# Hybrid layer: state space, gated linear and differential attention, then gated feed-forward

A Trainium2 kernel in Tile, and a series of changes to it. Each change is traced through the code, then its result is given.

The kernel holds activations as feature blocks of 128 partitions by T = 256 token columns and streams the packed weights in chunks of eight 128 × 128 blocks through `wraw`; for every chunk but `H_LR`, ScalarE writes a high part `wh` and VectorE the remainder `wl`, both in `wsp`. For each block of a kind "a" job, `run` issues three float32r matmuls (high by high, high by low, low by high) into one PSUM bank taken from `self.g`, and an evacuation generator from `evac` later reads that bank and drops it. The generators are stepped by `tick` while the program is built; the `done` keys and the `Slots` free lists fix the order in which instructions are written, and the semaphores follow from the tile accesses. The feed-forward runs 43 hidden blocks in two parts of 22 and 21, and both parts' down sums are added into the residual stream in `hslot(j)` by `ev_downA` and `ev_downB`. `add_ss` sums squares through a ones matmul, and the last loop scales `h3` by `self.rr` and stores it to `out`.

## The inputs

The reference program's inputs, by name, type and shape:

~~~text
x: float32 [1, 256, 2048]
norm_mix_w: float32 [1, 2048]
w_in: float32 [1, 2048, 13328]
ssm_a_re: float32 [1, 64, 64]
ssm_a_im: float32 [1, 64, 64]
ssm_log_dt: float32 [1, 64]
ssm_b_re: float32 [1, 64, 64, 16]
ssm_b_im: float32 [1, 64, 64, 16]
ssm_c_re: float32 [1, 64, 16, 64]
ssm_c_im: float32 [1, 64, 16, 64]
ssm_d: float32 [1, 1024]
ssm_w_glu: float32 [1, 1024, 4096]
gla_w_gate: float32 [1, 16, 512]
gla_b_gate: float32 [1, 512]
gla_norm_w: float32 [1, 256]
gla_w_br: float32 [1, 1024, 2048]
diff_lam_q1: float32 [1, 128]
diff_lam_k1: float32 [1, 128]
diff_lam_q2: float32 [1, 128]
diff_lam_k2: float32 [1, 128]
diff_norm_w: float32 [1, 256]
diff_w_br: float32 [1, 1024, 2048]
w_out: float32 [1, 2048, 2048]
norm_ffn_w: float32 [1, 2048]
ffn_w_up: float32 [1, 2048, 11008]
ffn_conv_w: float32 [1, 3, 11008]
ffn_conv_b: float32 [1, 11008]
ffn_w_down: float32 [1, 5504, 2048]
norm_final_w: float32 [2048]
~~~

## The kernel

This version passes the check below. Parts that the changes do not touch are left out, as marked.

~~~python
from contextlib import ExitStack
import concourse.bass as bass
import concourse.tile as tile
from concourse import mybir
from concourse._compat import with_exitstack
F32 = mybir.dt.float32
F32R = mybir.dt.float32r
I32 = mybir.dt.int32
AF = mybir.ActivationFunctionType
ALU = mybir.AluOpType
AX = mybir.AxisListType
P = 128
T = 256
D_MODEL = 2048
KD = D_MODEL // P
NU = 8
HEADS = 4
NF = 43
NFA = 22
EPS = 1e-6
LAM_INIT = 0.8 - 0.6
HB = 8
HW = HB * P
AHEAD = 3
SOFT = 1
NBLOCKS = (
    NU * KD + HB + HEADS * (KD * 2 + KD * 2 + 2 * KD) + HEADS * (4 * KD + 2 * KD)
    + 16 * (KD + NU) + 16 * (KD + NU) + 16 * KD + 32 * NU + 16 * KD + 86 * KD + 16 * NF
)
NHALF = NBLOCKS // HB
H_LR = NU * KD // HB
C_WMIX, C_WFFN, C_WFIN = 0, 16, 32
C_GNW, C_DNW, C_GLAB, C_SSMD, C_LAM = 48, 50, 52, 56, 64
C_CONVW, C_CONVB = 68, 326
C_ARE, C_AIM, C_LDT = 412, 444, 476
C_ID, C_ONES, C_MASK, C_CROSS = 508, 636, 764, 892
NCONST = 956
S_U8, S_HD, S_KC, S_M, S_TMP, S_W8, S_B, S_CT, S_DD, S_KT, S_XS = 0, 2048, 4096, 5120, 6144, 6656, 7680, 7808, 8064, 8192, 8320
S_HP, S_Y, S_TG, S_C = 6656, 7168, 7680, 9728
S_END = 9856
N_POOL = 9
N_RES = 20
N_EVP = 6
AR_N = S_END + (N_POOL + N_EVP + N_RES) * T
class Slots:
    def __init__(self, aps, slow=False):
        self.aps, self.slow, self.late = aps, slow, []
        self.free = list(range(len(aps)))
        self.back = {}
    def take(self, n):
        if len(self.free) < n:
            return None
        got, self.free = self.free[:n], self.free[n:]
        return got
def grab(pool, n=1):
    while True:
        got = pool.take(n)
        if got is not None:
            return [(pool, i, pool.aps[i]) for i in got]
        yield None
def drop(*slots):
    for pool, i, _ in slots:
        assert i not in pool.free
        if i in pool.back:
            home, k = pool.back.pop(i)
            home.free.append(k)
        elif pool.slow:
            pool.late.append(i)
        else:
            pool.free.append(i)
def give(pool, *slots):
    for _, _, ap in slots:
        pool.free.append(len(pool.aps))
        pool.aps.append(ap)
class Builder:
    SLACK = 1300
    def __init__(self, ctx, tc, wpk, xT, cst, smask, wg, dtab, bpk, cpk, cup, dpk, out):
        self.tc, self.nc = tc, tc.nc
        self.wpk, self.xT, self.cst_d = wpk, xT, cst
        self.smask_d, self.wg_d, self.dtab_d, self.bpk, self.cpk, self.cup, self.dpk, self.out = smask, wg, dtab, bpk, cpk, cup, dpk, out
        self.t = dict(pe=0.0, dve=0.0, act=0.0, pool=0.0)
        self.evs, self.bgs, self.s5 = [], [], []
        self.done = set()
        self.stalls, self.urgent = [], set()
        self.dep = 0
        sb = ctx.enter_context(tc.tile_pool(name="sb", bufs=1))
        ps = ctx.enter_context(tc.tile_pool(name="ps", bufs=1, space=bass.MemoryType.PSUM))
        dr = ctx.enter_context(tc.tile_pool(name="dr", bufs=1, space=bass.MemoryType.DRAM))
        self.wraw = ctx.enter_context(tc.tile_pool(name="wraw", bufs=4))
        self.wsp = ctx.enter_context(tc.tile_pool(name="wsp", bufs=4))
        self.ar = sb.tile([P, AR_N], F32, name="ar")
        self.hlx = sb.tile([P, KD * 2 * T], F32R, name="hlx")
        self.hlm = sb.tile([P, KD * 2 * T], F32R, name="hlm")
        self.hlz = sb.tile([P, NU * 2 * T], F32R, name="hlz")
        self.c = sb.tile([P, NCONST], F32, name="cst")
        self.misc = sb.tile([P, 560], F32, name="misc")
        self.uscr = dr.tile([NU * P, T], F32, name="uscr")
        self.zscr = dr.tile([NU * P, T], F32, name="zscr")
        banks = [ps.tile([P, 512], F32, name=f"bank{i}") for i in range(8)]
        self.g = Slots(banks[0:6])
        self.mm_ = Slots(banks[6:8], True)
        self.sps, self.ops_ = Slots(banks[3:5], True), Slots(banks[5:6], True)
        self.sps.free, self.ops_.free = [], []
        self.lent = {}
        ar = self.ar
        self.pool = Slots([ar[:, S_END + i * T:S_END + (i + 1) * T] for i in range(N_POOL)])
        o = S_END + N_POOL * T
        self.evp = Slots([ar[:, o + i * T:o + (i + 1) * T] for i in range(N_EVP)])
        o += N_EVP * T
        self.rp = Slots([ar[:, o + i * T:o + (i + 1) * T] for i in range(N_RES)])
        self.xraw = ar[:, 0:KD * T]
        m = self.misc
        self.eps, self.one, self.neps, self.neglam, self.dnw = m[:, 0:1], m[:, 1:2], m[:, 2:3], m[:, 3:4], m[:, 4:6]
        self.r0c = m[:, 6:8]
        self.dl = m[:, 8:40]
        self.small = m[:, 40:64]
        self.tiny = m[:, 544:560]
        self.s5c = m[:, 64:544]
        self.ident = self.c[:, C_ID:C_ID + P]
        self.ones = self.c[:, C_ONES:C_ONES + P]
    def _n(self, ap):
        n = 1
        for s in ap.shape[1:]:
            n *= s
        return n
    def mm(self, out, lhsT, rhs, start, stop, r=False):
        n = self._n(rhs)
        self.t["pe"] += n / 2.4 if r else max(64, n) * 4 / 2.4
        return self.nc.tensor.matmul(out, lhsT, rhs, start=start, stop=stop)
    def tr(self, out, in_):
        self.t["pe"] += 107
        return self.nc.tensor.transpose(out, in_, self.ident)
    def act(self, out, in_, func, **kw):
        self.t["act"] += 130 + max(self._n(out), self._n(in_)) / 1.25
        return self.nc.scalar.activation(out, in_, func, **kw)
    def tt(self, out, a, b, op, eng="dve"):
        n = self._n(out)
        if eng == "dve":
            self.t["dve"] += (n + 65) / 0.96 + self.dep
            return self.nc.vector.tensor_tensor(out=out, in0=a, in1=b, op=op)
        else:
            self.t["pool"] += 130 + n * 2.15
            return self.nc.gpsimd.tensor_tensor(out=out, in0=a, in1=b, op=op)
    def stt(self, out, a, s, b, op0, op1):
        self.t["dve"] += (self._n(out) + 65) / 0.96 + self.dep
        return self.nc.vector.scalar_tensor_tensor(out=out, in0=a, scalar=s, in1=b, op0=op0, op1=op1)
    def ts(self, out, a, s1, op0, s2=None, op1=None):
        self.t["dve"] += (self._n(out) / 2 + 65) / 0.96 + self.dep
        if op1 is None:
            return self.nc.vector.tensor_scalar(out=out, in0=a, scalar1=s1, scalar2=None, op0=op0)
        else:
            return self.nc.vector.tensor_scalar(out=out, in0=a, scalar1=s1, scalar2=s2, op0=op0, op1=op1)
    def step(self, gens, g):
        try:
            return next(g)
        except StopIteration:
            gens.remove(g)
            return None
    def tick(self, force=False):
        for p in (self.mm_, self.sps, self.ops_):
            p.free, p.late = p.free + p.late, []
        for g in list(self.evs):
            n = 40 if g in self.urgent else 1
            while n and g in self.evs:
                n -= self.step(self.evs, g) is not SOFT
        base = self.t["pe"]
        for e in ("dve", "act", "pool"):
# ... lines 168 to 172 left out
        self.dep = 60 if "par" in self.done else 130
        while late and not force and max(self.t["dve"], self.t["act"]) < base + self.SLACK:
            late = [g for g in late if self.step(self.s5, g) is SOFT]
        self.dep = 0
# ... lines 177 to 179 left out
    def where(self):
        def deep(g):
            while g.gi_yieldfrom is not None and hasattr(g.gi_yieldfrom, "gi_frame"):
                g = g.gi_yieldfrom
                yield f"{g.gi_code.co_name}:{g.gi_frame.f_lineno if g.gi_frame else None}"
        fr = [len(p.free) for p in (self.pool, self.rp, self.evp, self.g, self.mm_, self.sps, self.ops_)]
        return fr, [(g.gi_code.co_name, g.gi_frame.f_lineno, list(deep(g))) for g in self.evs + self.bgs + self.s5]
    def need(self, key, why=""):
        n = 0
        while key not in self.done:
            self.tick(force=2 if key[0] in "sz" else 1)
            n += 1
            assert n < 1000, (key, self.h, self.where())
        if n:
            self.stalls.append((key, n, self.h))
    def wait(self, key):
        while key not in self.done:
            yield None
    def load(self, h):
        if h >= NHALF:
            return
        r = self.wraw.tile([P, HW], F32, tag="raw", name=f"raw{h}")
        if h < 2:
            for i in range(4):
                w = HW // 4
                self.nc.sync.dma_start(r[:, i * w:(i + 1) * w], self.wpk[h][:, i * w:(i + 1) * w])
        else:
            self.nc.sync.dma_start(r, self.wpk[h])
        self.raw[h] = r
    def split(self, h):
        if h >= NHALF:
            return
        r = self.raw.pop(h)
        wh = self.wsp.tile([P, HW], F32R, tag="wh", name=f"wh{h}")
        wl = None if h == H_LR else self.wsp.tile([P, HW], F32R, tag="wl", name=f"wl{h}")
        n = 2 if h < 2 else 1
        w = HW // n
        if h == H_LR:
            wh = wh.bitcast(F32)
            o, i = (a[:, 0:32 * KD].rearrange("p (k c) -> p k c", c=32) for a in (wh, r))
            self.tt(o, i, self.c[:, C_WMIX:C_WMIX + KD].unsqueeze(2).to_broadcast([P, KD, 32]), ALU.mult)
            n = 0
        for i in range(n):
            s = slice(i * w, (i + 1) * w)
            self.act(wh[:, s], r[:, s], AF.Copy)
            self.tt(wl[:, s], r[:, s], wh[:, s], ALU.subtract)
        self.wt[h] = (wh, wl)
        self.load(h + 4)
        if h == 1:
            self.load_x(3)
        if h == 3:
            self.nc.sync.dma_start(self.c[:, C_CONVW:NCONST], self.cst_d[:, C_CONVW:NCONST])
    def hilo(self, dst, src, scale=None):
        if scale is None:
            self.act(dst[:, 0:T], src, AF.Copy)
        else:
            self.act(dst[:, 0:T], src, AF.Identity, scale=scale)
    def lopart(self, dst, src, scale=None):
        if scale is None:
            self.tt(dst[:, T:2 * T], src, dst[:, 0:T], ALU.subtract)
        else:
            self.stt(dst[:, T:2 * T], src, scale, dst[:, 0:T], ALU.mult, ALU.subtract)
    def rstd(self, bank, scale, y0, a, far=False):
        self.act(y0, bank, AF.Abs_reciprocal_sqrt, scale=scale, bias=self.eps)
        yield None
        if far:
            yield None
        self.stt(a, y0, -0.5 * scale, y0, ALU.mult, ALU.mult)
        yield SOFT
        self.stt(a, bank, EPS / scale, a, ALU.add, ALU.mult)
        yield SOFT
        self.stt(y0, a, 1.5, y0, ALU.add, ALU.mult)
        yield None
    def slot(self, arena, k):
        return arena[:, k * 2 * T:(k + 1) * 2 * T]
    def job(self, xs, evac, kind="a", keys=None, hot=False):
        self.run([(xs, evac, kind, keys)], [(0, i) for i in range(len(xs))], (0,) if hot else ())
    def pair(self, a, b, cut):
        n = len(a[0])
        self.run([a[:2] + ("a", a[2]), b[:2] + ("a", b[2])],
                 [(t, i) for r in (range(cut), range(cut, n)) for t in range(2) for i in r])
    def run(self, tiles, order, hot=()):
        ps = [None] * len(tiles)
        seen = set()
        for t, i in order:
            xs, evac, kind, keys = tiles[t]
            nb = len(xs)
            per = 2 if kind == "b" else 1
            if ps[t] is None:
                n = 0
                while not self.g.free:
                    self.tick(force=1)
                    n += 1
                    assert n < 200, ("no bank", self.h, self.where())
                if n:
                    self.stalls.append(("bank", n, self.h))
                ps[t] = [(self.g, e, self.g.aps[e]) for e in self.g.take(1)]
            if keys is not None:
                self.need(keys[i])
            h = self.b // HB
            if self.b % HB == 0 and h not in seen:
                seen.add(h)
                self.h = h
                self.split(h + AHEAD)
                if h in (1, 3):
                    self.split_x(2 + h // 2)
            wh, wl = self.wt[h]
            c = (self.b % HB) * P
            x = xs[i]
            st, en = i == 0, i == nb - 1
            if kind == "t":
                r = slice(32 * (i % 4), 32 * (i % 4) + 32)
                self.mm(ps[t][0][2][r, 0:T], wh[:, 32 * i:32 * i + 32], x, i < 4, i >= nb - 4)
                per = HB if en else 0
            elif kind == "a":
                bank = ps[t][0][2]
                xh, xl = x[:, 0:T], x[:, T:2 * T]
                self.mm(bank[:, 0:T], wh[:, c:c + P], xh, st, False, True)
                self.mm(bank[:, 0:T], wh[:, c:c + P], xl, False, False, True)
                self.mm(bank[:, 0:T], wl[:, c:c + P], xh, False, en, True)
            else:
                for k in range(2):
                    bank = ps[t][0][2][:, k * T:(k + 1) * T]
                    xh, xl = x[:, k * P:(k + 1) * P], x[:, T + k * P:T + (k + 1) * P]
                    self.mm(bank, xh, wh[:, c:c + 2 * P], st and k == 0, False, True)
                    self.mm(bank, xl, wh[:, c:c + 2 * P], False, False, True)
                    self.mm(bank, xh, wl[:, c:c + 2 * P], False, en and k == 1, True)
            self.b += per
            if per and self.b % HB == 0:
                self.wt.pop(h)
                self.tick()
            if en:
                g = evac(ps[t])
                self.evs.append(g)
                if t in hot:
                    self.urgent.add(g)
    def start(self):
        nc = self.nc
        self.raw, self.wt, self.b, self.h = {}, {}, 0, 0
        G = 4 * T
        xd = self.xT.rearrange("p k t -> p (k t)")
        self.load_x = lambda g: nc.sync.dma_start(self.xraw[:, g * G:(g + 1) * G], xd[:, g * G:(g + 1) * G])
        nc.gpsimd.memset(self.one, 1.0)
        nc.gpsimd.memset(self.eps, EPS)
        self.act(self.tiny[:, 0:1], self.one, AF.Abs_reciprocal_sqrt)
        warm = self.evp.aps[0]
        nc.vector.memset(warm, 0.0)
        for _ in range(7):
            nc.tensor.matmul(self.mm_.aps[0][:, 0:T], warm[:, 0:P], warm, start=True, stop=True)
        nc.sync.dma_start(self.c[:, 0:C_CONVW], self.cst_d[:, 0:C_CONVW])
        self.load_x(0)
        self.load(0)
        self.load(1)
        self.load_x(1)
        self.load(2)
        self.load(3)
        self.load_x(2)
        self.split_x(0)
        for h in range(AHEAD):
            self.split(h)
            if h == 1:
                self.split_x(1)
        self.wg = [(self.rp, i, self.rp.aps[i]) for i in self.rp.take(2)]
        for i in range(2):
            nc.gpsimd.dma_start(self.wg[i][2], self.wg_d[:, i * T:(i + 1) * T])
        self.bgs.append(self.norm_x())
        self.s5.append(self.s5_params())
    def split_x(self, g):
        for k in range(4 * g, 4 * g + 4):
            xk = self.xraw[:, k * T:(k + 1) * T]
            w = self.c[:, C_WMIX + k:C_WMIX + k + 1]
            self.hilo(self.slot(self.hlx, k), xk, scale=w)
            self.lopart(self.slot(self.hlx, k), xk, scale=w)
            self.done.add(("X", k))
    def norm_x(self):
        G = 4 * T
        sq = [self.ar[:, S_M + i * G:S_M + (i + 1) * G] for i in range(3)]
        for g in range(4):
            while ("X", 4 * g + 3) not in self.done:
                yield None
            d = sq[min(g, 2)]
# ... lines 361 to 384 left out
    def ev_u(self, j):
        def gen(ps):
            yield from self.wait("R0")
            (u,) = yield from grab(self.pool)
            self.tt(u[2].rearrange("p (t j) -> p j t", t=8), ps[0][2][:, 0:T].rearrange("p (j t) -> p j t", t=8),
                    self.r0[2].rearrange("p (j t) -> p j t", t=8), ALU.mult)
            drop(ps[0])
            yield None
            self.nc.sync.dma_start(self.uscr[j * P:(j + 1) * P, :], u[2])
            drop(u)
            self.done.add(("u", j))
        return gen
    def pexp(self, out, x, t1, t2):
        L2E = 1.4426950408889634
        MG = 12582912.0
# ... lines 400 to 422 left out
    def cmul(self, dst, src, ar, apm, tmp):
        self.tt(dst, src, ar, ALU.mult)
        self.tt(tmp, src[:, :, ::-1, :], apm, ALU.mult)
        yield SOFT
        self.tt(dst, dst, tmp, ALU.add)
        yield SOFT
    def s5_params(self):
# ... lines 430 to 460 left out
        MG = 12582912.0
# ... lines 462 to 468 left out
        PI = 3.1415925
# ... lines 470 to 528 left out
    def powers(self, X, src, first, s0, TM):
        def bc(nm, n):
            r, pm = self.F if nm == 0 else self.A[nm]
            return (r[:, s0:s0 + 4].unsqueeze(2).unsqueeze(3).to_broadcast([P, 4, 2, n]),
                    pm[:, s0:s0 + 4, :].unsqueeze(3).to_broadcast([P, 4, 2, n]),
                    TM[:, 0:8 * n].rearrange("p (s r x) -> p s r x", s=4, r=2))
        yield from self.cmul(X[:, :, :, 0:16], src, *bc(first, 16))
        yield from self.cmul(X[:, :, :, 16:32], X[:, :, :, 0:16], *bc(1, 16))
        yield from self.cmul(X[:, :, :, 32:64], X[:, :, :, 0:32], *bc(2, 32))
        yield from self.cmul(X[:, :, :, 64:128], X[:, :, :, 0:64], *bc(4, 64))
    def s5_front(self):
# ... lines 540 to 543 left out
        M = ar[:, S_M:S_M + 1024].rearrange("p (s r x) -> p s r x", s=4, r=2)
        TM = ar[:, S_TMP:S_TMP + 512]
        W8 = ar[:, S_W8:S_W8 + 1024]
        W8v = W8.rearrange("p (s r h x) -> p s r h x", s=4, r=2, h=2)
        B = ar[:, S_B:S_B + 128]
        B4 = B.rearrange("p (s r c) -> p s r c", s=4, r=2)
        CT = ar[:, S_CT:S_CT + 256]
        CT4 = CT.rearrange("p (s r x) -> p s r x", s=4, r=2)
        DD = ar[0:16, S_DD:S_DD + 128]
        HD = ar[:, S_HD:S_HD + 2048].rearrange("p (j s r) -> p j s r", s=32, r=2)
        KC = ar[:, S_KC:S_KC + 1024]
# ... lines 555 to 608 left out
    def s5_states(self, o, b, kb, HD, KC, DD):
        nc, ar = self.nc, self.ar
        KT = ar[:, S_KT:S_KT + 128]
        XS = ar[:, S_XS:S_XS + 512]
# ... lines 613 to 636 left out
    def s5_back(self, U8, CA, TM, HD, KC):
        nc, ar = self.nc, self.ar
        HP = ar[:, S_HP:S_HP + 512].rearrange("p (s r g j) -> p s r g j", s=4, r=2, g=2)
        Y = ar[:, S_Y:S_Y + 512].rearrange("p (g j) -> p g j", j=32)
        TG = ar[:, S_TG:S_TG + 2048]
        TG3 = TG.rearrange("p (t x) -> p t x", t=8)
        TG4 = TG.rearrange("p (t g c) -> p t g c", t=8, c=16)
        C = ar[:, S_C:S_C + 128]
# ... lines 645 to 707 left out
    def ev_alr(self, ps):
        (self.sm, self.alr) = yield from grab(self.rp, 2)
        self.ho = yield from grab(self.rp, 2)
        self.hofree = True
        self.nc.gpsimd.dma_start(self.sm[2], self.smask_d)
        self.done.add("alr")
        self.tt(self.alr[2], ps[0][2][:, 0:T], self.r0[2], ALU.mult)
        drop(ps[0])
        self.bgs.insert(0, self.gla_gates())
        self.bgs.insert(1, self.gla_body())
# ... lines 718 to 745 left out
    def ev_sum(self, name, h, i):
        def gen(ps):
            yield from self.wait("R0")
            (s,) = yield from grab(self.pool)
            self.tt(s[2], ps[0][2][:, 0:T], self.r0[2], ALU.mult)
            drop(ps[0])
            self.proj[name, h, i] = s
            self.done.add((name, h, i))
        return gen
    def ev_v(self, name, h, func=AF.Copy):
        def gen(ps):
            for t in range(2):
                (s,) = yield from grab(self.pool)
                self.act(s[2], ps[0][2][:, t * T:(t + 1) * T], func, scale=self.r0c[:, t:t + 1])
                self.proj[name, h, t] = s
            drop(ps[0])
            self.done.add((name, h))
        return gen
    def gla_body(self):
        (bd,) = yield from grab(self.rp)
        S = yield from grab(self.rp, 3)
# ... lines 767 to 771 left out
        def odd(ap):
            return ap.rearrange("p (n c) -> p n c", c=32)[:, 1::2, :]
# ... lines 774 to 854 left out
    def head_out(self, ob, h, nw, base, rname):
        S = self.ho
        while not self.hofree:
            yield None
        self.hofree = False
# ... lines 860 to 894 left out
    def diff_body(self):
        (dt,) = yield from grab(self.rp)
        S = yield from grab(self.rp, 5)
# ... lines 898 to 964 left out
    def ev_sig(self, name, j, pool):
        def gen(ps):
            (o,) = yield from grab(pool)
            self.tt(o[2], ps[0][2][:, 0:T], self.r0[2], ALU.mult)
            drop(ps[0])
            yield SOFT
            self.act(o[2], o[2], AF.Sigmoid)
            self.proj[name, j] = o
            self.done.add((name, j))
        return gen
    def ev_yb(self, j):
        def gen(ps):
            yield from self.wait(("sB", j))
            g = self.proj["sB", j]
            self.tt(g[2], ps[0][2][:, 0:T], g[2], ALU.mult)
            drop(ps[0])
            self.proj["m", j] = g
            yield None
        return gen
    def ev_yc(self, j):
        def gen(ps):
            yield from self.wait(("sC", j))
            g, m = self.proj["sC", j], self.proj["m", j]
            self.tt(g[2], ps[0][2][:, 0:T], g[2], ALU.mult)
            drop(ps[0])
            yield None
            self.tt(m[2], m[2], g[2], ALU.add, eng="pool")
            drop(g)
            yield None
        return gen
    def ev_gate(self, j):
        def gen(ps):
            (s,) = yield from grab(self.evp)
            self.act(s[2], ps[0][2][:, 0:T], AF.Sigmoid)
            drop(ps[0])
            yield from self.wait(("sA", j))
            yield SOFT
            a = self.proj["sA", j]
            self.tt(s[2], s[2], a[2], ALU.mult)
            drop(a)
            self.proj["gate", j] = s
            self.done.add(("gate", j))
        return gen
    def ev_val(self, j):
        def gen(ps):
            yield from self.wait(("gate", j))
            s, m = self.proj["gate", j], self.proj["m", j]
            self.tt(s[2], ps[0][2][:, 0:T], s[2], ALU.mult)
            drop(ps[0])
            yield SOFT
            self.tt(m[2], m[2], s[2], ALU.add)
            drop(s)
            yield None
            self.hilo(self.slot(self.hlm, j), m[2])
            yield None
            self.lopart(self.slot(self.hlm, j), m[2])
            drop(m)
            self.done.add(("mg", j))
        return gen
    def hslot(self, j):
        return self.ar[:, (KD + j) * T:(KD + j + 1) * T]
    def add_ss(self, h, j, key):
        (s,) = yield from grab(self.fp)
        self.act(s[2], h, AF.Square)
        if j == 0:
            self.ss = s
            return
        if j < KD - 1:
            yield None
            if j > 1:
                yield from self.wait((key, j - 1))
            self.tt(self.ss[2], self.ss[2], s[2], ALU.add, eng="pool")
            drop(s)
            if j == KD - 2:
                (self.sb,) = yield from grab(self.mm_)
                (self.rr, self.ra) = yield from grab(self.fp, 2)
                yield None
                yield None
                self.act(self.rr[2][:, 0:1], self.eps, AF.Abs_reciprocal_sqrt)
                self.mm(self.sb[2][:, 0:T], self.ones, self.ss[2], True, False)
            self.done.add((key, j))
            return
        yield from self.wait((key, j - 1))
        b, r, a = self.sb, self.rr, self.ra
        if key == "R1":
            yield None
        self.mm(b[2][:, 0:T], self.ones, s[2], False, True)
        yield from self.rstd(b[2][:, 0:T], 1.0 / D_MODEL, r[2], a[2])
        drop(b, a, s, self.ss)
        self.done.add(key)
    def ev_out(self, j):
        def gen(ps):
            h = self.hslot(j)
            self.tt(h, ps[0][2][:, 0:T], self.ar[:, j * T:(j + 1) * T], ALU.add)
            drop(ps[0])
            yield None
            w = self.c[:, C_WFFN + j:C_WFFN + j + 1]
            self.hilo(self.slot(self.hlx, j), h, scale=w)
            yield None
            self.lopart(self.slot(self.hlx, j), h, scale=w)
            self.done.add(("h2", j))
            yield from self.add_ss(h, j, "R1")
        return gen
    def ev_up(self, f, gate, dst):
        def gen(ps):
            yield from self.wait("R1")
            (u,) = yield from grab(self.ub)
            self.tt(u[2][:, 2:2 + T], ps[0][2][:, 0:T], self.rr[2], ALU.mult)
            drop(ps[0])
            (s,) = yield from grab(self.evp)
            yield None
            ch = f + (NF if gate else 0)
            w = [self.c[:, C_CONVW + 3 * ch + i:C_CONVW + 3 * ch + i + 1] for i in range(3)]
            self.act(s[2], u[2][:, 2:2 + T], AF.Identity, scale=w[2], bias=self.c[:, C_CONVB + ch:C_CONVB + ch + 1])
            yield None
            self.stt(s[2], u[2][:, 1:1 + T], w[1], s[2], ALU.mult, ALU.add)
            yield SOFT
            self.stt(s[2], u[2][:, 0:T], w[0], s[2], ALU.mult, ALU.add)
            drop(u)
            if not gate:
                self.proj["uv", f] = s
                self.done.add(("uv", f))
                return
            yield None
            self.act(s[2], s[2], AF.Silu)
            yield from self.wait(("uv", f))
            yield None
            v = self.proj["uv", f]
            self.tt(v[2], v[2], s[2], ALU.mult)
            drop(s)
            yield None
            self.hilo(dst, v[2])
            yield None
            self.lopart(dst, v[2])
            drop(v)
            self.done.add(("act", f))
        return gen
    def ev_downA(self, j):
        def gen(ps):
            h = self.hslot(j)
            self.tt(h, ps[0][2][:, 0:T], h, ALU.add)
            drop(ps[0])
            yield None
        return gen
    def ev_downB(self, j):
        def gen(ps):
            h = self.hslot(j)
            self.tt(h, ps[0][2][:, 0:T], h, ALU.add)
            drop(ps[0])
            if j < KD - 1:
                yield None
            yield from self.add_ss(h, j, "R2")
            if j < KD - 1:
                self.act(h, h, AF.Identity, scale=self.c[:, C_WFIN + j:C_WFIN + j + 1])
            self.done.add(("fin", j))
        return gen
    def build(self):
        nc = self.nc
        self.proj = {}
        self.start()
        X = [self.slot(self.hlx, k) for k in range(KD)]
        OG = [self.slot(self.hlm, k) for k in range(8)]
        OD = [self.slot(self.hlm, 8 + k) for k in range(8)]
        Z = [self.slot(self.hlz, k) for k in range(8)]
        self.run([(X, self.ev_u(j), "a", [("X", k) for k in range(KD)]) for j in range(4)],
                 [(t, 4 * g + i) for g in range(4) for t in range(4) for i in range(4)])
        for j in range(4, NU):
            self.job(X, self.ev_u(j))
        for i, home in ((3, (self.sps, 0)), (4, (self.sps, 1)), (5, (self.ops_, 0))):
            if i in self.g.free:
                self.g.free.remove(i)
                home[0].free.append(home[1])
            else:
                self.g.back[i] = home
        self.job([self.xraw[:, k * T:(k + 1) * T] for k in range(KD)], self.ev_alr, kind="t")
        for h in range(HEADS):
            self.job(X, self.ev_sum("k", h, 0))
            self.job(X, self.ev_sum("q", h, 0))
            self.job(X, self.ev_v("v", h), kind="b")
            self.job(X, self.ev_v("r", h, AF.Silu), kind="b")
        self.bgs.insert(0, self.diff_body())
        for h in range(HEADS):
            for m in range(2):
                self.job(X, self.ev_sum("dq", h, m))
            for m in range(2):
                self.job(X, self.ev_sum("dk", h, m))
            self.job(X, self.ev_v("dv", h), kind="b")
        for j in range(KD):
            self.job(X, self.ev_sig("sB", j, self.pool))
            self.job(OG, self.ev_yb(j), keys=[("o", k) for k in range(8)])
        for j in range(KD):
            self.job(X, self.ev_sig("sC", j, self.pool))
            self.job(OD, self.ev_yc(j), keys=[("o", 8 + k) for k in range(8)])
        NA = 7
        for j in range(NA):
            self.job(X, self.ev_sig("sA", j, self.pool))
        kz = [("z", k) for k in range(8)]
        for j in range(KD):
            if j >= NA:
                self.job(X, self.ev_sig("sA", j, self.pool))
            self.job(Z, self.ev_gate(j), keys=kz)
            self.job(Z, self.ev_val(j), keys=kz, hot=j == KD - 1)
            if j == 2:
                self.need("s5")
                give(self.g, *[(None, None, bk) for bk in self.sps.aps + self.ops_.aps + self.mm_.aps[1:]])
                self.mm_.free = [0]
                nc.sync.dma_start(self.ar[:, 0:KD * T], self.xT.rearrange("p k t -> p (k t)"))
        self.fp = self.pool
        drop(self.r0)
        kmg = [("mg", k) for k in range(KD)]
        MG = [self.slot(self.hlm, k) for k in range(KD)]
        self.pair((MG, self.ev_out(0), kmg), (MG, self.ev_out(1), kmg), 14)
        for j in range(2, KD):
            self.job(MG, self.ev_out(j), keys=kmg, hot=j >= KD - 2)
        o = 2 * KD * T
        self.ub = Slots([self.ar[:, o + i * 264:o + i * 264 + 2 + T] for i in range(4)])
        for u in self.ub.aps:
            nc.gpsimd.memset(u[:, 0:2], 0.0)
        kh = [("h2", k) for k in range(KD)]
        slots = [self.slot(self.hlm, k) for k in range(KD)] + [self.slot(self.hlz, k) for k in range(8)]
        f0 = 0
        for part, nf in enumerate((NFA, NF - NFA)):
            for f in range(f0, f0 + nf):
                up = [(X, self.ev_up(f, g, slots[f - f0]), kh) for g in (False, True)]
                if f == 0:
                    self.pair(*up, 14)
                else:
                    last = f == f0 + nf - 1
                    self.job(X, up[0][1], hot=last)
                    self.job(X, up[1][1], hot=last)
            ka = [("act", f) for f in range(f0, f0 + nf)]
            dn = [(slots[:nf], (self.ev_downA if part == 0 else self.ev_downB)(j), ka) for j in range(KD)]
            self.pair(dn[0], dn[1], nf - 2)
            for j in range(2, KD):
                self.job(slots[:nf], dn[j][1], hot=part == 1 and j >= KD - 2)
            f0 += nf
            if part == 0:
                r1 = self.rr
        self.need("R2")
        while self.evs:
            self.tick(force=True)
        h3 = self.ar[:, KD * T:2 * KD * T].rearrange("p (k t) -> p k t", t=T)
        od = self.out.rearrange("k p t -> p k t")
        r = self.rr[2]
        def rb(n):
            return r.unsqueeze(1).to_broadcast([P, n, T])
        for e, (j0, n) in enumerate(((0, 1), (12, 2), (1, 3), (4, 3), (14, 1), (7, 3), (10, 2), (15, 1))):
            v = h3[:, j0:j0 + n, :]
            if j0 == KD - 1:
                self.stt(v[:, 0, :], v[:, 0, :], self.c[:, C_WFIN + j0:C_WFIN + j0 + 1], r, ALU.mult, ALU.mult)
            else:
                self.tt(v, v, rb(n), ALU.mult, eng="pool" if 12 <= j0 < 15 else "dve")
            (nc.sync, nc.scalar)[e % 2].dma_start(od[:, j0:j0 + n, :], v)
@with_exitstack
def hybrid_kernel(ctx: ExitStack, tc: tile.TileContext, wpk, xT, cst, smask, wg, dtab, bpk, cpk, cup, dpk, out):
    ctx.enter_context(tc.manual_schedule())
    b = Builder(ctx, tc, wpk, xT, cst, smask, wg, dtab, bpk, cpk, cup, dpk, out)
    b.build()
    return b
def pack(inp):
    import numpy as np
    f32 = np.float32
    a = {k: np.asarray(v, dtype=f32) if np.asarray(v).dtype == f32 else np.asarray(v) for k, v in inp.items()}
    def blocks(w):
        k, n = w.shape
        return w.reshape(k // P, P, n // P, P).transpose(2, 0, 1, 3)
    def flat(b):
        return b.reshape(-1, P, P)
    w_in = a["w_in"][0]
    offs = np.cumsum([0, 1024, 512, 512, 1024, 1024, 16, 1024, 1024, 1024, 6144])
    u, q, k, v, r, alr, dq, dk, dv, gt = (w_in[:, offs[i]:offs[i + 1]] for i in range(10))
    u = blocks(u)
    lr = np.pad(alr, ((0, 0), (0, 16))).reshape(4, 4, P, 32).transpose(0, 2, 1, 3).reshape(4, P, P)
    lr = np.pad(lr, ((0, HB - 4), (0, 0), (0, 0)))
    seq = [flat(u[0:4].reshape(4, 4, 4, P, P).transpose(1, 0, 2, 3, 4)), flat(u[4:]), lr]
    q, k, v, r, dq, dk, dv, gt = (blocks(w) for w in (q, k, v, r, dq, dk, dv, gt))
    for h in range(HEADS):
        seq += [k[h], q[h], flat(v[2 * h:2 * h + 2].transpose(1, 0, 2, 3)),
                flat(r[2 * h:2 * h + 2].transpose(1, 0, 2, 3))]
    for h in range(HEADS):
        seq += [flat(dq[2 * h:2 * h + 2]), flat(dk[2 * h:2 * h + 2]),
                flat(dv[2 * h:2 * h + 2].transpose(1, 0, 2, 3))]
    for g, w in ((1, "gla_w_br"), (2, "diff_w_br")):
        br = blocks(a[w][0])
        for j in range(KD):
            seq += [gt[16 * g + j], br[j]]
    glu = blocks(a["ssm_w_glu"][0])
    NA = 7
    for j in range(NA):
        seq += [gt[j]]
    for j in range(KD):
        if j >= NA:
            seq += [gt[j]]
        seq += [glu[KD + j], glu[j]]
    def paired(x, y, cut):
        return [x[:cut], y[:cut], x[cut:], y[cut:]]
    wo = blocks(a["w_out"][0])
    seq += paired(wo[0], wo[1], 14) + [flat(wo[2:])]
    up, down = blocks(a["ffn_w_up"][0]), blocks(a["ffn_w_down"][0])
    for f0, f1 in ((0, NFA), (NFA, NF)):
        for f in range(f0, f1):
            seq += paired(up[f], up[NF + f], 14) if f == 0 else [up[f], up[NF + f]]
        dn = down[:, f0:f1]
        seq += paired(dn[0], dn[1], f1 - f0 - 2) + [flat(dn[2:])]
    wpk = np.concatenate([s.reshape(-1, P, P) for s in seq], axis=0)
    wpk = np.ascontiguousarray(wpk.reshape(NHALF, HB, P, P).transpose(0, 2, 1, 3)).reshape(NHALF, P, HW)
    def cols(vec):
        return vec.reshape(-1, P).T
# ... lines 1273 to 1284 left out
    def states(x):
        return x.reshape(32, 2, 64).transpose(1, 2, 0).reshape(P, 32)
# ... lines 1287 to 1291 left out
    wg = np.tile(np.pad(a["gla_w_gate"][0], ((0, 16), (0, 0))), (4, 1))
# ... lines 1293 to 1314 left out
_INS = ["wpk", "xT", "cst", "smask", "wg", "dtab", "bpk", "cpk", "cup", "dpk"]
_OUTS = [((KD, P, T), "float32")]
def kernel(**inputs):
    import numpy as _np
    import concourse.bacc as _bacc
    import concourse.tile as _tile
    from concourse import mybir as _mybir
    from concourse.bass_utils import run_bass_kernel_spmd as _run
# ... lines 1323 to 1325 left out
    for name in _INS:
        arr = _np.ascontiguousarray(packed[name])
        arrays[f"in_{name}_dram"] = arr
        args.append(nc.dram_tensor(f"in_{name}_dram", arr.shape, _mybir.dt.from_np(arr.dtype), kind="ExternalInput").ap())
    for i, (shape, dtype) in enumerate(_OUTS):
        dt = _mybir.dt.from_np(_np.dtype(dtype))
        args.append(nc.dram_tensor(f"out_{i}_dram", shape, dt, kind="ExternalOutput").ap())
# ... lines 1333 to 1338 left out
~~~

## The check

Each version is built for the chip and then run in the instruction-level simulator with its race detector on. The run must end, and the outputs must be finite and agree with the reference within bounds. A version can fail by a data race (a PSUM bank conflict among them), a semaphore race, a deadlock, NaN or inf, wrong values, a read of memory that it has not written, or a refusal by the build. The simulator fills memory that was never written with NaN and refuses most reads of bytes that still belong to an earlier tile. Tile gives a tile its slot at its first write; tiles of one tag take their slots in the order in which the code first writes them, while other ready work may be reordered; a deadlock over slots is found when the kernel is built.

## Change 1, to the kernel above

~~~diff
--- before.py
+++ after.py
@@ -23,6 +23,7 @@
 HW = HB * P
 AHEAD = 3
 SOFT = 1
+LINE = 16
 NBLOCKS = (
     NU * KD + HB + HEADS * (KD * 2 + KD * 2 + 2 * KD) + HEADS * (4 * KD + 2 * KD)
     + 16 * (KD + NU) + 16 * (KD + NU) + 16 * KD + 32 * NU + 16 * KD + 86 * KD + 16 * NF
@@ -291,9 +292,11 @@
                 r = slice(32 * (i % 4), 32 * (i % 4) + 32)
                 self.mm(ps[t][0][2][r, 0:T], wh[:, 32 * i:32 * i + 32], x, i < 4, i >= nb - 4)
                 per = HB if en else 0
-            elif kind == "a":
+            elif kind[0] == "a":
                 bank = ps[t][0][2]
                 xh, xl = x[:, 0:T], x[:, T:2 * T]
+                if kind not in ("a", "a1"):
+                    xh, xl = (v.rearrange("p (a b) -> p b a", a=int(kind[1:])) for v in (xh, xl))
                 self.mm(bank[:, 0:T], wh[:, c:c + P], xh, st, False, True)
                 self.mm(bank[:, 0:T], wh[:, c:c + P], xl, False, False, True)
                 self.mm(bank[:, 0:T], wl[:, c:c + P], xh, False, en, True)
@@ -1023,6 +1026,13 @@
         return gen
     def hslot(self, j):
         return self.ar[:, (KD + j) * T:(KD + j + 1) * T]
+    def turned(self, j):
+        return "a" + str((2, 4, 8, 32, 64, 1)[j % 6])
+    def add_bank(self, h, bank, j):
+        n = int(self.turned(j)[1:])
+        if n > 1:
+            h, bank = h.rearrange("p (a b) -> p a b", a=n), bank.rearrange("p (b a) -> p a b", a=n)
+        self.tt(h, bank, h, ALU.add)
     def add_ss(self, h, j, key):
         (s,) = yield from grab(self.fp)
         self.act(s[2], h, AF.Square)
@@ -1102,7 +1112,7 @@
     def ev_downA(self, j):
         def gen(ps):
             h = self.hslot(j)
-            self.tt(h, ps[0][2][:, 0:T], h, ALU.add)
+            self.add_bank(h, ps[0][2][:, 0:T], j)
             drop(ps[0])
             yield None
         return gen
~~~

The change lets `run` accept kinds such as "a4" that read the moving operand through a rearranged view, adds `LINE`, `turned` and `add_bank`, and has `ev_downA` add its bank through `add_bank`. Two things are to be checked: whether the column order that `run` writes for each `ev_downA` job is the order `add_bank` reads, and whether jobs of kind "a" elsewhere keep their operands and accumulation flags.

The first part's down jobs are issued by `self.pair(dn[0], dn[1], nf - 2)`, where `pair` puts the literal "a" in each tuple, and by `self.job` calls that pass no kind and so take the default "a". For kind "a", `run` skips the `rearrange`, so bank column c holds token c for all 256 columns. `add_bank` still takes n from `self.turned(j)`. For j = 1, n is 4, and its views pair `h` column 64a + b with bank column 4b + a. Token 1 (a = 0, b = 1) therefore receives column 4, which is token 4's down sum. n is 1 only for j = 5 and 11, so 14 of the 16 feature blocks mix tokens.

Elsewhere a kind "a" job passes `kind[0] == "a"`, keeps `xh` and `xl` plain, and keeps `st` on its first matmul and `en` on its last. Kinds "t" and "b" reach their own branches, so operands and flags hold there.

The mixed sums stay in `hslot(j)`. `ev_downB` adds to them, `add_ss` squares them, and `out` receives wrong values.

Verdict: it gives wrong values.

Result: the version gave wrong values.

~~~text
output 0 (1, 256, 2048): relative error 5.145e-01 (under 2e-2 is asked for); farthest at (0, 57, 212): 3.6047449111938477 for -17.658607482910156
~~~

## Change 2, to the kernel above

~~~diff
--- before.py
+++ after.py
@@ -254,9 +254,9 @@
         return arena[:, k * 2 * T:(k + 1) * 2 * T]
     def job(self, xs, evac, kind="a", keys=None, hot=False):
         self.run([(xs, evac, kind, keys)], [(0, i) for i in range(len(xs))], (0,) if hot else ())
-    def pair(self, a, b, cut):
+    def pair(self, a, b, cut, kinds=("a", "a")):
         n = len(a[0])
-        self.run([a[:2] + ("a", a[2]), b[:2] + ("a", b[2])],
+        self.run([a[:2] + (kinds[0], a[2]), b[:2] + (kinds[1], b[2])],
                  [(t, i) for r in (range(cut), range(cut, n)) for t in range(2) for i in r])
     def run(self, tiles, order, hot=()):
         ps = [None] * len(tiles)
@@ -291,9 +291,11 @@
                 r = slice(32 * (i % 4), 32 * (i % 4) + 32)
                 self.mm(ps[t][0][2][r, 0:T], wh[:, 32 * i:32 * i + 32], x, i < 4, i >= nb - 4)
                 per = HB if en else 0
-            elif kind == "a":
+            elif kind[0] == "a":
                 bank = ps[t][0][2]
                 xh, xl = x[:, 0:T], x[:, T:2 * T]
+                if kind not in ("a", "a1"):
+                    xh, xl = (v.rearrange("p (a b) -> p b a", a=int(kind[1:])) for v in (xh, xl))
                 self.mm(bank[:, 0:T], wh[:, c:c + P], xh, st, False, True)
                 self.mm(bank[:, 0:T], wh[:, c:c + P], xl, False, False, True)
                 self.mm(bank[:, 0:T], wl[:, c:c + P], xh, False, en, True)
@@ -1023,6 +1025,13 @@
         return gen
     def hslot(self, j):
         return self.ar[:, (KD + j) * T:(KD + j + 1) * T]
+    def turned(self, j):
+        return "a" + str((2, 4, 8, 32, 64, 1)[j % 6])
+    def add_bank(self, h, bank, j):
+        n = int(self.turned(j)[1:])
+        if n > 1:
+            h, bank = h.rearrange("p (a b) -> p a b", a=n), bank.rearrange("p (b a) -> p a b", a=n)
+        self.tt(h, bank, h, ALU.add)
     def add_ss(self, h, j, key):
         (s,) = yield from grab(self.fp)
         self.act(s[2], h, AF.Square)
@@ -1102,14 +1111,14 @@
     def ev_downA(self, j):
         def gen(ps):
             h = self.hslot(j)
-            self.tt(h, ps[0][2][:, 0:T], h, ALU.add)
+            self.add_bank(h, ps[0][2][:, 0:T], j)
             drop(ps[0])
             yield None
         return gen
     def ev_downB(self, j):
         def gen(ps):
             h = self.hslot(j)
-            self.tt(h, ps[0][2][:, 0:T], h, ALU.add)
+            self.add_bank(h, ps[0][2][:, 0:T], j)
             drop(ps[0])
             if j < KD - 1:
                 yield None
@@ -1194,9 +1203,9 @@
                     self.job(X, up[1][1], hot=last)
             ka = [("act", f) for f in range(f0, f0 + nf)]
             dn = [(slots[:nf], (self.ev_downA if part == 0 else self.ev_downB)(j), ka) for j in range(KD)]
-            self.pair(dn[0], dn[1], nf - 2)
+            self.pair(dn[0], dn[1], nf - 2, (self.turned(0), self.turned(1)))
             for j in range(2, KD):
-                self.job(slots[:nf], dn[j][1], hot=part == 1 and j >= KD - 2)
+                self.job(slots[:nf], dn[j][1], kind=self.turned(j), hot=part == 1 and j >= KD - 2)
             f0 += nf
             if part == 0:
                 r1 = self.rr
~~~

The change makes `run` read the moving operand of the down jobs in an order chosen by `turned(j)`, and has `ev_downA` and `ev_downB` add the bank through `add_bank`. Two things are to be checked: whether `add_bank` inverts, for every `j`, the order in which `run` filled the bank, and whether the three matmuls of each block put a token in the same bank column.

`run` views the moving operand as "p (a b) -> p b a" with a = n, so position b·n + a streams token a·(256/n) + b. A matmul computes `lhsT.T @ rhs`, so bank column b·n + a holds that token's sum. `add_bank` views `h` as "p (a b) -> p a b" and the bank as "p (b a) -> p a b", so element (a, b) pairs token a·(256/n) + b with column b·n + a. That is the inverse. The values 2, 4, 8, 32 and 64 all divide 256; for n = 1 both sides skip the view. Both parts pass `self.turned(0), self.turned(1)` to `pair` and `kind=self.turned(j)` to `job`, and the evacuation of job j uses the same j.

The generator expression turns both `xh` and `xl`, and the second and third matmuls reuse those views, so the three products of a block put a token in one column. All 22 or 21 blocks of a job share its kind, and `pair` keeps one bank per tile with its own kind. The sums reach `hslot(j)` in token order in both parts.

Verdict: it passes the check.

Result: the version passed the check.

## Change 3, on top of change 2

~~~diff
--- before.py
+++ after.py
@@ -1111,7 +1111,7 @@
     def ev_downA(self, j):
         def gen(ps):
             h = self.hslot(j)
-            self.add_bank(h, ps[0][2][:, 0:T], j)
+            self.tt(h, ps[0][2][:, 0:T], h, ALU.add)
             drop(ps[0])
             yield None
         return gen
~~~

The change has `ev_downA` add its bank to `hslot(j)` in plain column order instead of through `add_bank`, while `ev_downB` still uses `add_bank`. Two things are to be checked: whether the kinds passed for the first part's down jobs leave the bank in the order `ev_downA` reads, and whether `hslot(j)` holds tokens in the same order for `ev_downA` and `ev_downB`.

The call `self.pair(dn[0], dn[1], nf - 2, (self.turned(0), self.turned(1)))` stands inside the loop over both parts, and so does `kind=self.turned(j)`, so the first part's 22-block jobs are also turned. For j = 4 the kind is "a64": `run` streams token 4a + b at position 64b + a. Column 1 is b = 0, a = 1 and holds token 4; column 64 is b = 1, a = 0 and holds token 1. `ev_downA` now executes `self.tt(h, ps[0][2][:, 0:T], h, ALU.add)`, which adds column 1 to token 1, so token 1 gets token 4's partial sum. Only kind "a1", for j = 5 and 11, leaves the bank plain; 14 of 16 blocks are added out of order.

`ev_out` wrote `hslot(j)` in token order, and `ev_downB` adds its own bank through `add_bank`, also in token order. The two evacuations agree about `h`, and nothing in `ev_downB` moves the misplaced first-part sums. They pass through `add_ss` and the final scaling into `out`, which holds wrong values.

Verdict: it gives wrong values.

Result: the version gave wrong values.

~~~text
output 0 (1, 256, 2048): relative error 5.144e-01 (under 2e-2 is asked for); farthest at (0, 10, 599): -14.828492164611816 for 7.2592453956604
~~~

## Change 4, on top of change 2

~~~diff
--- before.py
+++ after.py
@@ -1118,7 +1118,7 @@
     def ev_downB(self, j):
         def gen(ps):
             h = self.hslot(j)
-            self.add_bank(h, ps[0][2][:, 0:T], j)
+            self.tt(h, ps[0][2][:, 0:T], h, ALU.add)
             drop(ps[0])
             if j < KD - 1:
                 yield None
~~~

The change has `ev_downB` add its bank to `hslot(j)` in plain column order instead of through `add_bank`, while `ev_downA` still uses `add_bank`. Two things are to be checked: whether `hslot(j)` reaches `add_ss` and the output in the token order that `self.rr` and `out` expect, and whether the second part's bank columns are in the order `ev_downB` reads.

`ev_out` adds a plain bank to the plain residual columns `self.ar[:, j * T:(j + 1) * T]`, so `hslot(j)` starts in token order, and `ev_downA` keeps it so through `add_bank`. After `ev_downB`, `add_ss` squares `h` column by column, the ones matmul sums each column over the partitions, and the last loop multiplies column t of `h3` by column t of `self.rr` and stores it to token t of `out`. None of these lines reorders columns, so each needs token t in column t when `ev_downB` finishes.

The second part's jobs carry `kind=self.turned(j)`. For j = 14, 14 % 6 is 2 and n is 8: `run` puts token 32a + b in column 8b + a. Column 8 (b = 1, a = 0) holds token 1, and column 1 (b = 0, a = 1) holds token 32. The plain `self.tt(h, ps[0][2][:, 0:T], h, ALU.add)` adds column 1 to token 1, so token 1 receives token 32's sum over 21 blocks. All j except 5 and 11 are mixed this way, and both `self.rr` and `out` take in the wrong values.

Verdict: it gives wrong values.

Result: the version gave wrong values.

~~~text
output 0 (1, 256, 2048): relative error 4.948e-01 (under 2e-2 is asked for); farthest at (0, 160, 1851): -8.789172172546387 for 13.045191764831543
~~~

## Change 5, to the kernel above

This one passes the check and is taken as given; later changes start from it.

~~~diff
--- before.py
+++ after.py
@@ -23,6 +23,7 @@
 HW = HB * P
 AHEAD = 3
 SOFT = 1
+LINE = 16
 NBLOCKS = (
     NU * KD + HB + HEADS * (KD * 2 + KD * 2 + 2 * KD) + HEADS * (4 * KD + 2 * KD)
     + 16 * (KD + NU) + 16 * (KD + NU) + 16 * KD + 32 * NU + 16 * KD + 86 * KD + 16 * NF
@@ -88,7 +89,7 @@
         dr = ctx.enter_context(tc.tile_pool(name="dr", bufs=1, space=bass.MemoryType.DRAM))
         self.wraw = ctx.enter_context(tc.tile_pool(name="wraw", bufs=4))
         self.wsp = ctx.enter_context(tc.tile_pool(name="wsp", bufs=4))
-        self.ar = sb.tile([P, AR_N], F32, name="ar")
+        self.ar = sb.tile([P, AR_N + LINE], F32, name="ar")
         self.hlx = sb.tile([P, KD * 2 * T], F32R, name="hlx")
         self.hlm = sb.tile([P, KD * 2 * T], F32R, name="hlm")
         self.hlz = sb.tile([P, NU * 2 * T], F32R, name="hlz")
~~~

## Change 6, on top of change 5

~~~diff
--- before.py
+++ after.py
@@ -1024,6 +1024,13 @@
         return gen
     def hslot(self, j):
         return self.ar[:, (KD + j) * T:(KD + j + 1) * T]
+    def turned(self, j):
+        return "a" + str((2, 4, 8, 32, 64, 1)[j % 6])
+    def add_bank(self, h, bank, j):
+        n = int(self.turned(j)[1:])
+        if n > 1:
+            h, bank = h.rearrange("p (a b) -> p a b", a=n), bank.rearrange("p (b a) -> p a b", a=n)
+        self.tt(h, bank, h, ALU.add)
     def add_ss(self, h, j, key):
         (s,) = yield from grab(self.fp)
         self.act(s[2], h, AF.Square)
@@ -1110,7 +1117,7 @@
     def ev_downB(self, j):
         def gen(ps):
             h = self.hslot(j)
-            self.tt(h, ps[0][2][:, 0:T], h, ALU.add)
+            self.add_bank(h, ps[0][2][:, 0:T], j)
             drop(ps[0])
             if j < KD - 1:
                 yield None
~~~

The change adds `turned` and `add_bank` and has `ev_downB` add its bank to `hslot(j)` through `add_bank`, which views both operands through `rearrange`. Two things are to be checked: whether the bank columns that `run` fills for `ev_downB` are in the order `add_bank` reads for each `j`, and whether the rearranged views of `h` and `bank` agree in shape and cover all `T` columns.

In the version it starts from, `run` has the branch `elif kind == "a":`, and that branch streams `x[:, 0:T]` and `x[:, T:2 * T]` without any rearranged view. The second part's down jobs come from `pair`, which writes "a", and from `job` with its default "a". Bank column c therefore holds token c. `add_bank` assumes another order: for j = 14, `self.turned(j)` is "a8", and `h` column 32a + b is paired with bank column 8b + a. Token 1 (a = 0, b = 1) gets column 8, the sum of token 8, and token 32 (a = 1, b = 0) gets column 1. Only j = 5 and 11 have n = 1, so 14 of 16 blocks are wrong.

Both views have shape [128, n, 256/n], and every n in the tuple divides 256, so each names all 256 columns once. The build accepts them and no stale column is read; the fault is purely the pairing.

`ev_downB` then hands the mixed `h` to `add_ss`, so `self.rr` is computed from it too, and the last loop stores wrong values to `out`.

Verdict: it gives wrong values.

Result: the version gave wrong values.

~~~text
output 0 (1, 256, 2048): relative error 4.948e-01 (under 2e-2 is asked for); farthest at (0, 20, 1851): 12.466054916381836 for -8.145678520202637
~~~
